# A change to a kernel

A Trainium2 kernel in Tile. Each change is traced through the code before it is run; then its result is given, and at the end why.

## The inputs

From the reference program:

~~~python
D_MODEL = 1024
BATCH = 1
SEQ = 512
DEPTH = 2
GRID_W = 64
NA_HEADS = 16
NA_HEAD_DIM = D_MODEL // NA_HEADS
NA_WIN_H = 8
NA_WIN_W = 16
MLA_HEADS = 16
MLA_Q_LORA = D_MODEL // 4
MLA_KV_LORA = D_MODEL // 8
MLA_NOPE = 64
MLA_ROPE = 32
MLA_V = 64
ROPE_THETA = 10000.0
Q_BLOCK = 128
FFN_DIM = 2816
N_EXPERTS = 8
TOP_K = 2
EXPERT_DIM = 1792
NORM_EPS = 1e-6
kernel_name = "hybrid_na_mla_moe_adaln_encoder"
_drawn_inputs = setup_inputs
def setup_inputs(seed: int = 0) -> dict:
    key = jax.random.key(seed)
    ks = iter(jax.random.split(key, 32))
    n_even = (DEPTH + 1) // 2
    n_odd = DEPTH // 2
    D = D_MODEL
    def nrm(shape, fan_in, mult=1.0):
        return jax.random.normal(next(ks), shape, jnp.float32) * (mult * fan_in ** -0.5)
    return {
        "x": jax.random.normal(next(ks), (BATCH, SEQ, D), jnp.float32),
        "c": jax.random.normal(next(ks), (BATCH, D), jnp.float32),
        "w_ada": nrm((DEPTH, D, 6 * D), D, 0.5),
        "b_ada": 0.02 * jax.random.normal(next(ks), (DEPTH, 6 * D), jnp.float32),
        "na_w_qkv": nrm((n_even, D, 3 * D), D),
        "na_rpb": 0.1 * jax.random.normal(next(ks), (n_even, NA_HEADS, 2 * NA_WIN_H - 1, 2 * NA_WIN_W - 1), jnp.float32),
        "na_w_o": nrm((n_even, D, D), D),
        "ffn_w_gu": nrm((n_even, D, 2 * FFN_DIM), D),
        "ffn_w_down": nrm((n_even, FFN_DIM, D), FFN_DIM),
        "mla_w_down": nrm((n_odd, D, MLA_Q_LORA + MLA_KV_LORA + MLA_ROPE), D),
        "mla_q_norm": 1.0 + 0.01 * jax.random.normal(next(ks), (n_odd, MLA_Q_LORA), jnp.float32),
        "mla_w_uq": nrm((n_odd, MLA_Q_LORA, MLA_HEADS * (MLA_NOPE + MLA_ROPE)), MLA_Q_LORA),
        "mla_kv_norm": 1.0 + 0.01 * jax.random.normal(next(ks), (n_odd, MLA_KV_LORA), jnp.float32),
        "mla_w_ukv": nrm((n_odd, MLA_KV_LORA, MLA_HEADS * (MLA_NOPE + MLA_V)), MLA_KV_LORA),
        "mla_w_o": nrm((n_odd, MLA_HEADS * MLA_V, D), MLA_HEADS * MLA_V),
        "moe_w_router": nrm((n_odd, D, N_EXPERTS), D),
        "moe_w_gu": nrm((n_odd, N_EXPERTS, D, 2 * EXPERT_DIM), D),
        "moe_w_down": nrm((n_odd, N_EXPERTS, EXPERT_DIM, D), EXPERT_DIM),
        "final_norm": 1.0 + 0.01 * jax.random.normal(next(ks), (D,), jnp.float32),
    }
def setup_inputs(seed=0):
    import zlib
    import numpy as np
    out = dict(_drawn_inputs(seed))
    spreads = {}
    factors = {'na_rpb': 5.34, 'mla_q_norm': 8.0, 'mla_kv_norm': 8.0, 'final_norm': 5.825}
    for name, (base, spread) in spreads.items():
        noise = np.random.default_rng([zlib.crc32(name.encode()), seed]).standard_normal(out[name].shape)
        drawn = base * np.exp(spread * noise) if base else spread * noise
        out[name] = __import__('jax').numpy.asarray(drawn.astype(out[name].dtype))
    for name, factor in factors.items():
        out[name] = (out[name] * factor).astype(out[name].dtype)
    return out
~~~

## The kernel

This version passes the check below. Parts that the changes do not touch are left out, as marked.

~~~python
from contextlib import ExitStack
import numpy as np
import concourse.bass as bass
import concourse.tile as tile
from concourse import mybir
from concourse.masks import make_identity
F32 = mybir.dt.float32
F32R = mybir.dt.float32r
I32 = mybir.dt.int32
AF = mybir.ActivationFunctionType
OP = mybir.AluOpType
AX = mybir.AxisListType
ET = mybir.EngineType
PSUM = bass.MemoryType.PSUM
DRAM = bass.MemoryType.DRAM
P = 128
S = 512
D = 1024
KD = D // P
NH = 16
HD = 64
FF = 2816
NE = 8
ED = 1792
CAP = 256
EPS = 1e-6
# ... lines 27 to 38 left out
MANUAL = True
AHEAD = 2
N_FIRST = 2
NKT = 3
MLA_POOL = 2
NQB = 4
FEW = 64
BG = 1, 2, 1, 0, 1, 1
NORM_A, NORM_B = 2, 5
NORM_AT = 4, 6
ALL = slice(0, S)
# ... lines 50 to 55 stand in the diff
        self.dbg = dbg
        pool = lambda name, bufs, **kw: ctx.enter_context(tc.tile_pool(name=name, bufs=bufs, **kw))
        self.consts = pool("consts", 1)
        self.big = pool("big", 3)
        self.rawp = pool("raw", N_RAW)
        self.splitp = pool("split", N_SPLIT)
        self.dram = pool("dram", 1, space=DRAM)
        self.Y = self.dram.tile([(NE - 1) * CAP, D], F32, name="Y")
        self.jobs = []
        self.done = {}
        self.emitted = 0
# ... lines 67 to 71 left out
        self.piece = self.pool_every = 0
    def add_slots(self, pool, n, big, raw_pool, n_raw):
        self.extra = pool
        self.slots = ["split"] * N_SPLIT + ["extra"] * n + ["big"] * big
# ... lines 76 to 79 left out
    def add_split(self, key, srcs, nk, cols, perm=None):
        self.jobs.append(("split", key, srcs, nk, cols, perm))
# ... lines 82 to 84 left out
    def need(self, key, ahead=1):
        while key not in self.done:
            self.emit()
        idx = self.done[key][2]
        n, extra = idx + 1, 0
# ... lines 90 to 96 left out
    def emit(self):
# ... lines 98 to 104 left out
        else:
            _, key, srcs, nk, cols, perm = job
            hi, lo = self.emit_split(srcs, nk, cols, perm, raw=self.loaded.pop(i, None))
            self.done[key] = (hi, lo, i)
    def preload(self, n, limit=None):
        for i in range(self.emitted + len(self.loaded), min(self.emitted + n, limit or len(self.jobs))):
            if self.jobs[i][0] == "adac":
                self.loaded[i] = self.load_ada_cols(*self.jobs[i][1])
            else:
                _, _, srcs, nk, _, _ = self.jobs[i]
                self.loaded[i] = self.load_raw(srcs, nk)
    def raw_tile(self, shape):
        n = int(np.prod(shape[1:]))
# ... lines 118 to 123 left out
        if len(shape) == 3:
            v = v.rearrange("p (a b) -> p a b", a=shape[1])
        return v
    def split_tiles(self, shape, pool=None):
        n = int(np.prod(shape[1:]))
# ... lines 129 to 132 left out
        if kind == "big":
            both = [self.big_split[:, i, 0:n] for i in range(2)]
# ... lines 135 to 137 left out
        return [v.rearrange("p (a b) -> p a b", a=shape[1]) for v in both]
    def load_raw(self, srcs, nk):
        raw = self.raw_tile([P, nk, sum(s.shape[-1] for _, s in srcs)])
        for c0, src in srcs:
            if len(src.shape) == 3:
# ... lines 143 to 145 left out
            self.nc.sync.dma_start(raw[:, :, c0:c0 + src.shape[2]], src)
        return raw
    def emit_split(self, srcs, nk, cols, perm=None, pool=None, raw=None):
# ... lines 149 to 151 left out
        w = raw.shape[-1]
        hi, lo = self.split_tiles([P, nk, cols], pool)
# ... lines 154 to 156 left out
        for _ in self.pieces(hi, lo, raw):
            pass
        return hi, lo
    def pieces(self, hi, lo, raw, early=0):
        nc = self.nc
        step = max(1, 1024 // raw.shape[-1])
        parts = [slice(a, min(raw.shape[1], a + step)) for a in range(0, raw.shape[1], step)]
        if early:
            for c in parts:
                nc.scalar.copy(hi[:, c], raw[:, c])
            yield
        for c in parts:
            if not early:
                nc.scalar.copy(hi[:, c], raw[:, c])
            self.piece += 1
            eng = nc.gpsimd if self.pool_every and self.piece % self.pool_every == 0 else nc.vector
            eng.tensor_tensor(lo[:, c], raw[:, c], hi[:, c].bitcast(F32), op=OP.subtract)
        yield
    def split_steps(self, job, raw):
        _, key, _, nk, cols, _ = job
        hi, lo = self.split_tiles([P, nk, cols])
        self.done[key] = (hi, lo, self.emitted)
        return self.pieces(hi, lo, raw, 1)
    def split_piece(self, hi, lo, src):
        self.nc.scalar.copy(hi, src)
        self.nc.vector.tensor_sub(lo, src, hi.bitcast(F32))
    def emit_ada(self, layer, which, j):
        nc = self.nc
        raw = self.raw_tile([P, 2, D])
        src = self.d["w_ada"][layer, :, which * D:(which + 1) * D].rearrange("(p j) n -> p j n", p=P)
        nc.sync.dma_start(raw, src[:, 2 * j:2 * j + 2, :])
        if j == 0:
            self.ada_acc = self.accp.tile([P, D], F32, name="ada_acc")
        acc = self.ada_acc
        for i in range(2):
# ... lines 192 to 194 left out
            else:
                nc.vector.scalar_tensor_tensor(acc, raw[:, i], c, acc, op0=OP.mult, op1=OP.add)
# ... lines 197 to 201 left out
    def ada_finish(self, acc, layer, which, m0, n):
        nc = self.nc
        for a in range(0, n, 4):
# ... lines 205 to 209 left out
            nc.vector.tensor_reduce(t[:, 0:c], ps[:, 0:c], axis=AX.X, op=OP.add)
            self.ada_add(t[:, 0:c], layer, which, m0 + a)
    def load_ada_cols(self, layer, which, b):
        raw = self.raw_tile([P, KD, 256])
        c0 = which * D + b * 256
        self.nc.sync.dma_start(raw, self.d["w_ada"][layer, :, c0:c0 + 256].rearrange("(p j) n -> p j n", p=P))
# ... lines 216 to 220 left out
        ps = self.mm.tile([P, S], F32, name="ada_ps", tag="mm")
# ... lines 222 to 227 left out
    def ada_columns(self):
        nc = self.nc
        for row, layer, which, b in self.ada_rows:
            ps = self.mm.tile([P, S], F32, name="ada_ps", tag="mm")
            for m in range(2):
                nc.tensor.matmul(ps[:, m:m + 1], row[:, m * P:(m + 1) * P], self.ones[:, 0:1], start=True, stop=True)
            self.ada_add(ps[:, 0:2], layer, which, 2 * b)
        self.ada_rows = []
    def ada_add(self, sums, layer, which, m0):
        c0 = (layer * 6 + which) * KD + m0
        col = self.mod[:, c0:c0 + sums.shape[1]]
        self.nc.vector.scalar_tensor_tensor(col, sums, 1.0 if which in (1, 4) else 0.0, col, op0=OP.add, op1=OP.add)
# ... lines 240 to 242 left out
    def proj(self, hi, lo, m, act_hi, act_lo, nk, cols=P, tok=ALL):
        ps = self.mm.tile([P, S], F32, name="mm", tag="mm")
        for k in range(nk):
            self.step(ps[0:cols], hi, lo, m * P, act_hi, act_lo, k, nk, tok)
        return ps
    def step(self, ps, hi, lo, c0, act_hi, act_lo, k, nk, tok=ALL):
        c = slice(c0, c0 + ps.shape[0])
        self.passes(ps[:, tok], hi[:, k, c], lo[:, k, c], act_hi[k][:, tok], act_lo[k][:, tok], k == 0, k == nk - 1)
    def passes(self, ps, ah, al, bh, bl, first, last):
        nc = self.nc
        nc.tensor.matmul(ps, ah, bh, start=first, stop=False)
        nc.tensor.matmul(ps, ah, bl, start=False, stop=False)
        nc.tensor.matmul(ps, al, bh, start=False, stop=last)
# ... lines 256 to 267 left out
        ps = self.mm.tile([P, S], F32, name="st_ps", tag="mm")
# ... lines 269 to 303 left out
        yield from self.rstd_steps([(acc, D)], eng=nc.vector)
# ... lines 305 to 322 left out
    def residual(self, xT, m, ps, layer, which, tok=ALL):
# ... lines 324 to 346 left out
        for _ in steps:
# ... lines 348 to 355 left out
    def setup(self):
# ... lines 357 to 366 left out
        self.ones = c.tile([P, P], F32, name="ones")
# ... lines 368 to 371 left out
        ps = self.mm.tile([P, S], F32, name="b_ps", tag="mm")
        nc.tensor.transpose(ps[:, 0:96], brow, self.ident[0:96, 0:96])
        nc.vector.tensor_copy(self.mod, ps[:, 0:96])
    def plan(self):
# ... lines 376 to 399 left out
        for g, (f0, f1) in enumerate(self.ffn_groups()):
            for f in range(f0, f1, 2):
                for t in range(2):
                    c0 = t * FF + f * P
# ... lines 404 to 409 left out
        wm = d["mla_w_down"][0]
# ... lines 411 to 445 left out
        if self.dbg is not None and name in self.d:
            self.nc.sync.dma_start(self.d[name], t)
    def na_phase(self):
        nc, tc, d = self.nc, self.tc, self.d
        with ExitStack() as es:
# ... lines 451 to 453 left out
            st = pool("na_static", 1)
# ... lines 455 to 483 left out
            with tc.manual_schedule(), tc.tile_pool(name="na_first", bufs=1, space=PSUM) as ps_f:
# ... lines 485 to 493 left out
                sums = self.x_stats(xT, self.new_big("squares"))
# ... lines 495 to 529 left out
            w2 = pool("na_w2", 2)
# ... lines 531 to 661 left out
    def ffn_phase(self, xT, hH, hL, norm):
        nc, tc = self.nc, self.tc
        with ExitStack() as es:
            pool = lambda name, bufs, **kw: es.enter_context(tc.tile_pool(name=name, bufs=bufs, **kw))
            ap = pool("ffn_a", 10)
            w2 = pool("ffn_w2", 2)
# ... lines 668 to 715 left out
    def mla_phase(self, xT, hH, hL, norm):
        nc, tc, d = self.nc, self.tc, self.d
        scale = 96.0 ** -0.5
        with ExitStack() as es:
            pool = lambda name, bufs, **kw: es.enter_context(tc.tile_pool(name=name, bufs=bufs, **kw))
            st = self.mlap = pool("mla_static", 1)
            w2 = pool("mla_w2", 2)
# ... lines 723 to 738 left out
            def latent(psums, tok):
                accs = [(a, n * P) for a, n in zip(sq, (2, 1))]
                parts = [(0, cq, 0), (0, cq, 1), (1, ckv, 0)]
# ... lines 742 to 764 left out
            XT = self.dram.tile([P, KD, S], F32, name="X2T")
# ... lines 766 to 856 left out
    def moe_plan(self):
        d = self.d
        for e in range(NE):
            wgu, wd = d["moe_w_gu"][0, e], d["moe_w_down"][0, e]
            for j in range(7):
                for t in range(2):
                    rows = wgu[t * 512:(t + 1) * 512]
# ... lines 864 to 868 left out
    def router(self, small, hp, ps_a, ps_b, ps_c, cst):
# ... lines 870 to 927 left out
        def rest(R, C, T, idx0, ps_y):
# ... lines 929 to 948 left out
            V.tensor_tensor(pw, pw, bc(mx, 2, 8), op=OP.mult)
            def chosen(name, val):
                out = small(name, 8)
                V.tensor_tensor(prod, sab, val, op=OP.mult)
                V.tensor_reduce(out, prod.rearrange("p c i e -> p (c i) e"), axis=AX.X, op=OP.add)
# ... lines 954 to 957 left out
            dest, wm, near = small("dest", 8, dt=I32), small("wm", 8), small("near", 8)
            q, r, col = small("q", 8), small("r", 8), small("col", 8)
            V.tensor_scalar(q, place, 128.0, None, op0=OP.is_ge)
            for lim in (256.0, 384.0):
                V.scalar_tensor_tensor(q, place, lim, q, op0=OP.is_ge, op1=OP.add)
            V.scalar_tensor_tensor(r, q, -128.0, place, op0=OP.mult, op1=OP.add)
            V.scalar_tensor_tensor(col, ce, 4.0, q, op0=OP.mult, op1=OP.add)
            yield
            ps = ps_y.tile([P, S], F32, name="y", tag="y")
            for t in range(4):
                nc.tensor.matmul(ps[:, 0:1], onehot[:, t].bitcast(F32), tokid[:, t:t + 1], start=t == 0, stop=t == 3)
            V.tensor_scalar(idx0[:, 1:2], ps[:, 0:1], -1.0, 0.0, op0=OP.add, op1=OP.max)
            yield
            R, C = (x.rearrange("p (n c) -> p n c", n=8) for x in (R, C))
            W = T[:, 256:272].rearrange("p (n c) -> p n c", n=8)
            here = iota[:, 4 * (NE - 1):4 * (NE - 1) + 2]
            for n in range(8):
                nc.gpsimd.tensor_scalar(R[:, n], iota, r[:, n:n + 1], None, op0=OP.is_equal)
                nc.gpsimd.tensor_scalar(C[:, n], iota[:, 0:32], col[:, n:n + 1], tokid[:, n % 4:n % 4 + 1], op0=OP.is_equal, op1=OP.mult)
                nc.gpsimd.tensor_scalar(W[:, n], here, col[:, n:n + 1], w[:, n:n + 1], op0=OP.is_equal, op1=OP.mult)
            yield
            ps = ps_y.tile([P, S], F32, name="y", tag="y")
            for n in range(8):
                nc.tensor.matmul(ps[:, 0:32], R[:, n].bitcast(F32), C[:, n].bitcast(F32), start=n == 0, stop=n == 7)
            for n in range(8):
                nc.tensor.matmul(ps[:, 32:34], R[:, n].bitcast(F32), W[:, n], start=n == 0, stop=n == 7)
            tab, idx, w_row = small("tab", 32), small("idx", 32, dt=I32), small("w_row", 2)
            V.tensor_scalar(tab, ps[:, 0:32], -1.0, None, op0=OP.add)
            V.tensor_scalar(idx, tab, 0.0, None, op0=OP.max)
            V.tensor_copy(w_row, ps[:, 32:34])
            yield
            V.scalar_tensor_tensor(wm, place, float(CAP), w, op0=OP.is_lt, op1=OP.mult)
            V.scalar_tensor_tensor(wm, ce, NE - 1.0, wm, op0=OP.is_lt, op1=OP.mult)
            V.tensor_scalar(near, place, CAP - 1.0, None, op0=OP.min)
            V.scalar_tensor_tensor(near, ce, float(CAP), near, op0=OP.mult, op1=OP.add)
            V.tensor_scalar(dest, near, (NE - 1.0) * CAP - 1.0, None, op0=OP.min)
            self.rt = dict(idx=idx, tab=tab, dest=dest, wm=wm, w=w, r=r, col=col, w_row=w_row)
            yield
        return logits, first_rows, rest
    def moe_phase(self, xT, oH, oL):
        nc, tc, d = self.nc, self.tc, self.d
        with ExitStack() as es:
            pool = lambda name, bufs, **kw: es.enter_context(tc.tile_pool(name=name, bufs=bufs, **kw))
            early = pool("moe_early", 1, side="right")
            HT = self.dram.tile([S, D], F32, name="HT")
            XT = self.dram.tile([S, D], F32, name="XT")
            self.GF = self.dram.tile([1, D], F32, name="GF")
            Y = self.Y
            cst = early.tile([P, 204], F32, name="cst")
            nc.scalar.dma_start(cst, d["moe_const"][:, P:])
            small = lambda name, *shape, dt=F32: early.tile([P, *shape], dt, name=name)
            idx0, cnt = small("idx0", 2, dt=I32), small("cnt", 9, dt=I32)
            with ExitStack() as hs:
# ... lines 1011 to 1014 left out
                h_tok = hp.tile([P, 4, D], F32, name="h_tok")
                onehot = hp.tile([P, 4, P], F32, name="onehot")
                gf = hp.tile([1, D], F32, name="gf")
                nc.scalar.dma_start(gf, d["b_ada"][1:2, 5 * D:6 * D])
                logits, first_rows, rest = self.router(small, hp, *(ps_r.tile([P, S], F32, name=n) for n in ("ra", "rb", "rc")), cst)
# ... lines 1020 to 1035 left out
                for _ in norm(HALVES[1]):
                    pass
                first_rows(onehot, idx0, cnt)
# ... lines 1039 to 1041 left out
                for h in range(2):
                    ps = self.mm.tile([P, S], F32, name="ada_ps", tag="mm")
                    nc.tensor.matmul(ps, self.ones, self.ada_acc[:, h * S:(h + 1) * S], start=True, stop=True)
# ... lines 1045 to 1048 left out
            st = pool("moe_static", 1)
            w1 = pool("moe_w1", 1)
            w2 = pool("moe_w2", 2)
            ps_gu = pool("moe_gu", 2, space=PSUM)
            ps_y = pool("moe_y", 2, space=PSUM)
            ps_t = pool("moe_t", 1, space=PSUM)
            ps_1 = pool("moe_1", 1, space=PSUM)
            second = [ps_1.tile([P, S], F32, name=f"second{i}") for i in range(2)]
# ... lines 1057 to 1060 left out
            A = st.tile([P, 14, 512], F32R, name="a")
            xb1 = st.tile([P, D], F32, name="xb1")
            act1 = st.tile([P, 256], F32, name="act1")
            up1 = st.tile([FEW, 256], F32, name="up1")
            he_all, self.big_split = (self.big.tile([P, *n], F32R, name=w, tag="big") for w, n in (("he", (KD, 512)), ("hilo", (2, 2048))))
            self.big_raw = self.big.tile([P, 2, 2048], F32, name="raws", tag="big")
            x_tok = self.big_raw.rearrange("p a (b c) -> p (a b) c", b=2)
            def gather(out, table, i, column):
                nc.gpsimd.indirect_dma_start(out=out, out_offset=None, in_=table,
                                             in_offset=bass.IndirectOffsetOnAxis(ap=i[:, column:column + 1], axis=0))
            def rows_tile():
                return w1.tile([P, D], F32, name="xb")
# ... lines 1073 to 1079 left out
            def store_part(x, ks, b, ps, n=P):
                src = ps[:, 0:(ks.stop - ks.start) * n].rearrange("p (k t) -> p k t", t=n)
                self.split_piece(part(x, ks, b, 0, n), part(x, ks, b, 1, n), src)
            def rows0(he, t, h, b=0, ps=None):
# ... lines 1084 to 1086 left out
                store_part(he, slice(4 * h, 4 * h + 4), b, ps)
            def rows1(he, spare):
                for h, ps in enumerate((tp1, spare)):
                    turn_rows(ps, xb1, h)
                    store_part(he, slice(4 * h, 4 * h + 4), 1, ps)
            def rows1_few(he, spare):
                for h, ps in enumerate((tp1, spare)):
                    for k in range(4):
                        c = (4 * h + k) * P
                        nc.tensor.transpose(ps[:, k * FEW:(k + 1) * FEW], xb1[0:FEW, c:c + P], self.ident[0:FEW, 0:FEW])
                    store_part(he, slice(4 * h, 4 * h + 4), 1, ps, FEW)
            def passes(ps, xh, xl, wh, wl, first, last):
                nc.tensor.matmul(ps, xh, wh, start=first, stop=False)
                nc.tensor.matmul(ps, xh, wl, start=False, stop=False)
                nc.tensor.matmul(ps, xl, wh, start=False, stop=last)
# ... lines 1102 to 1111 left out
            def store_turn(A, j, b, ps):
                store_part(A, slice(2 * j, 2 * j + 2), b, ps)
            def down(ps, A, b, i, w, cols=ALL):
                out = ps[:, cols]
                for k in range(4 * i, min(14, 4 * i + 4)):
                    x = [part(A, k, b, z) for z in range(2)]
                    passes(out, x[0], x[1], w[0][:, k - 4 * i, cols], w[1][:, k - 4 * i, cols], k == 0, k == 13)
            def out_rows(e, n, b, ps):
                yo = w2.tile([P, S], F32, name="yo")
                nc.scalar.copy(yo, ps)
                r0 = e * CAP + b * P
                nc.gpsimd.dma_start(Y[r0:r0 + P, n * S:(n + 1) * S], yo)
            def act_tile():
                return w2.tile([P, 256], F32, name="act0")
# ... lines 1126 to 1129 left out
            def few_swiglu(ps):
                a = act1[0:FEW]
                for c, t in enumerate((a, up1)):
                    nc.scalar.copy(t, ps[FEW:P, c * 256:(c + 1) * 256])
                for c, t in enumerate((a, up1)):
# ... lines 1135 to 1137 left out
            def few_turn():
                for i in range(2):
                    nc.tensor.transpose(tp1[:, i * FEW:(i + 1) * FEW], act1[0:FEW, i * P:(i + 1) * P], self.ident[0:FEW, 0:FEW])
            def few_store(A, j):
                store_part(A, slice(2 * j, 2 * j + 2), 1, tp1, FEW)
            def few_out(e, n, ps):
                gs = w2.tile([P, S], F32, name="yo")[0:FEW]
                nc.scalar.copy(gs, ps[FEW:P])
                nc.vector.tensor_add(gs, ps[0:FEW], gs)
                r0 = e * CAP + P
# ... lines 1148 to 1156 stand in the diff
                    R = act1[:, 0:P]
                    for n in range(8):
                        nc.vector.tensor_scalar(R, iota, self.rt["r"][:, n:n + 1], None, op0=OP.is_equal)
                        nc.vector.tensor_scalar(C, iota[:, 0:32], self.rt["col"][:, n:n + 1], self.rt["w"][:, n:n + 1], op0=OP.is_equal, op1=OP.mult)
                        nc.tensor.matmul(ps[:, 0:32], R, C, start=n == 0, stop=n == 7)
                    nc.vector.tensor_copy(tab2[0][:, 1], far(ps[:, 0:32]))
                    nc.vector.tensor_copy(tab2[1], tab2[0])
                    cur = tab2[0]
                    io = op.tile([P, 2], I32, name="io")
                    oh = self.big_split[:, 0, 0:2 * S].rearrange("p (b t) -> p b t", b=2)
                    with tc.For_i(0, NE, 1) as e:
                        ew = lambda name: d[name][0, bass.ds(e, 1)]
                        nc.vector.tensor_scalar(io, cur[:, 0, 0], 0.0, None, op0=OP.max)
                        he = he_all
                        for b in range(2):
                            t = rows_tile()
                            gather(t, HT, io, b)
                            for i in range(4):
                                nc.vector.tensor_scalar(oh[:, b, i * P:(i + 1) * P], iota, float(i * P), cur[:, 0, 0, b:b + 1], op0=OP.add, op1=OP.is_equal)
                            for h in range(2):
                                rows0(he, t, h, b)
                        for j in range(7):
                            pss = [ps_gu.tile([P, S], F32, name="gu", tag="gu") for _ in range(2)]
                            for t in range(2):
                                rows = ew("moe_w_gu")[:, t * 512:(t + 1) * 512]
                                w = self.emit_split([(h * 256, rows[:, :, h * ED + j * 256:h * ED + (j + 1) * 256]) for h in range(2)],
# ... lines 1183 to 1185 left out
                            for b in range(2):
# ... lines 1187 to 1190 left out
                                store_turn(A, j, b, ps)
                        for n in range(2):
                            pss = [ps_y.tile([P, S], F32, name="y", tag="y") for _ in range(2)]
                            for i in range(4):
                                k0, k1 = 4 * i, min(14, 4 * i + 4)
                                w = self.emit_split([(0, ew("moe_w_down")[:, k0 * P:k1 * P, n * S:(n + 1) * S])], k1 - k0, 512, pool=self.extra)
                                for b in range(2):
                                    down(pss[b], A, b, i, w)
                            yo = []
                            for b in range(2):
                                t = w2.tile([P, S], F32, name="yo")
                                nc.vector.tensor_scalar_mul(t, pss[b], cur[:, 1, 0, b:b + 1])
                                yo.append(t)
                            for i in range(4):
                                ps = ps_gu.tile([P, S], F32, name="gu", tag="gu")
                                for b in range(2):
                                    nc.tensor.matmul(ps, oh[:, b, i * P:(i + 1) * P].bitcast(F32), yo[b], start=b == 0, stop=b == 1)
                                t = rows_tile()
                                nc.vector.tensor_mul(t[:, 0:S], ps, gf_row[:, n * S:(n + 1) * S])
                                xs = x_tok[:, i, n * S:(n + 1) * S]
# ... lines 1211 to 1219 stand in the diff
                with tc.If(n > P):
                    if few is None:
                        many()
                    else:
                        with tc.If(n > P + FEW) as wide:
                            many()
                        with wide.Else():
                            few()
            def second_rows(n, he, few_too, spare):
                second_block(n, lambda: rows1(he, spare), (lambda: rows1_few(he, spare)) if few_too else None)
            steps = [(e, s) for e in range(NE) for s in range(11)]
# ... lines 1231 to 1244 left out
            xb0 = rows_tile()
            gather(xb0, HT, idx0, 0)
            scratch = A[:, 10:13].rearrange("p a b -> p (a b)")
            tail = rest(scratch[:, 0:1024], scratch[:, 1024:1280], w2.tile([P, S], F32, name="yo"), idx0, ps_y)
            next(tail)
            for i in range(4):
                for h in range(2):
                    ps = ps_gu.tile([P, S], F32, name="gu", tag="gu")
                    turned(ps, xT, i, h)
                    nc.scalar.copy(x_tok[:, i, h * S:(h + 1) * S], ps)
            next(tail)
            with tc.If(n_next > P):
                gather(xb1, HT, idx0, 1)
            next(tail)
            he_next = he_all
            rows0(he_next, xb0, 0)
# ... lines 1261 to 1276 stand in the diff
                n, g = divmod(s - 7, 2)
                ws = [self.done[k][0:2] for k in step_jobs(i)]
                if s == 0:
                    n_reg, he = n_next, he_next
                    act0 = None
                if s == (3 if e == 0 else 1) and e < last:
                    n_next = count(e + 1)
                    xb0 = rows_tile()
                    gather(xb0, HT, idx, 4 * (e + 1))
                    with tc.If(n_next > P):
                        gather(xb1, HT, idx, 4 * (e + 1) + 1)
                owe = lambda *f: pend.append(f)
                if s < 7 or g == 0:
                    second.reverse()
                    ps1 = second[0]
                parts = [ALL] if e < last or s < 9 else HALVES if s == 9 else HALVES[0:1]
                if s < 7:
                    ps = ps_gu.tile([P, S], F32, name="gu", tag="gu")
                    for t in range(2):
                        gate_up(ps, he, 0, t, ws[t])
                    flush()
                    pend_reg, pend_few = n_reg, e < last
                    prev, act0 = act0, act_tile()
# ... lines 1300 to 1310 stand in the diff
                    ps = ps_t.tile([P, S], F32, name="tp", tag="tp")
                    turn(prev, ps)
                    store_turn(A, s - 1, 0, ps)
                    owe(lambda A=A, j=s - 1: store_turn(A, j, 1, tp1), lambda A=A, j=s - 1: few_store(A, j))
                if s < 7:
                    owe(lambda ps=ps1: swiglu(act1, ps), lambda ps=ps1: few_swiglu(ps))
                def many():
                    for t in range(2):
                        if s < 7:
                            gate_up(ps1, he, 1, t, ws[t])
                    if s >= 7:
                        for ps, cols in zip(second, parts):
                            for t in range(2):
                                down(ps, A, 1, 2 * g + t, ws[t], cols)
                    if prev is not None:
                        turn(act1, tp1)
                def few():
                    for t in range(2):
                        if s < 7:
                            few_rows(ps1, he, ws[t], 4 * t, 4 * t + 4, KD)
                        else:
                            k0 = 8 * g + 4 * t
                            few_rows(ps1, A, ws[t], k0, min(14, k0 + 4), 14)
                    if prev is not None:
                        few_turn()
                if i == 0:
                    second_rows(n_reg, he, True, second[1])
                second_block(n_reg, many, few if e < last else None)
                if s >= 7 and g == 1 and e < last:
                    out_rows(e, n, 0, py)
# ... lines 1341 to 1390 stand in the diff
                    if s in (7, 8):
                        rows0(he_next, xb0, s - 7, ps=ps_gu.tile([P, S], F32, name="gu", tag="gu"))
                    if s == 9:
                        second_rows(n_next, he_next, e + 1 < last, second[1])
                emit_to(2 * i + POST)
                if i == 0:
                    for t in range(4):
                        nc.scalar.dma_start(XT[t * P:(t + 1) * P], x_tok[:, t])
                if 1 <= i < 3:
                    next(tail)
                if i == 2:
# ... lines 1402 to 1441 stand in the diff
        k.plan()
        with ExitStack() as mm:
            k.mm_stack = mm
            k.mm = mm.enter_context(tc.tile_pool(name="mm", bufs=3, space=PSUM))
            k.accp = mm.enter_context(tc.tile_pool(name="acc", bufs=1))
            k.stat = mm.enter_context(tc.tile_pool(name="stat", bufs=1))
            k.stat2 = mm.enter_context(tc.tile_pool(name="stat2", bufs=3))
            state = k.na_phase()
            if dbg == "na":
                return
# ... lines 1452 to 1464 left out
def na_masks():
# ... lines 1466 to 1469 left out
    for v, b in enumerate((0, 1, 3)):
# ... lines 1471 to 1476 left out
def rope_table():
# ... lines 1478 to 1483 left out
    scale = 96.0 ** -0.5
    return np.concatenate([cos, sin, -scale * cos, -scale * sin], 0).astype(np.float32)
# ... lines 1486 to 1506 left out
def kernel(**inputs):
# ... lines 1508 to 1511 left out
    for name, a in host_inputs(inputs).items():
        arrays[f"in_{name}_dram"] = a
        aps[name] = nc.dram_tensor(f"in_{name}_dram", a.shape, mybir.dt.from_np(a.dtype), kind="ExternalInput").ap()
    aps["out"] = nc.dram_tensor("out_0_dram", (S, D), F32, kind="ExternalOutput").ap()
# ... lines 1516 to 1522 left out
~~~

## The check

Each version is built for the chip and then run in the instruction-level simulator with its race detector on. The run must end, and the outputs must be finite and agree with the reference within bounds. A version can fail by a data race, a semaphore race, a deadlock, NaN or inf, wrong values, a read of memory that it has not written, or a refusal by the build. The simulator fills memory that was never written with NaN and refuses most reads of bytes that still belong to an earlier tile. Tile gives a tile its slot at its first write; tiles of one tag take their slots in the order in which the code first writes them, while other ready work may be reordered; a deadlock over slots is found when the kernel is built.

## Change 1, to the kernel above

~~~diff
--- before.py
+++ after.py
@@ -50,6 +50,8 @@
 HALVES = slice(0, S // 2), slice(S // 2, S)
 PRE, POST = 4, 6
 PIECES = slice(0, S), slice(S, S + 256), slice(S + 256, D)
+ADDS = {2: (0, 1), 3: (2, 3), 4: (4, 5), 5: (6,), 6: (7,)}
+FETCH = {1: (0, 1), 2: (2, 3), 3: (4, 5), 4: (6,), 5: (7,)}
 class Kernel:
     def __init__(self, ctx, tc, d, dbg=None):
         self.ctx, self.tc, self.nc, self.d = ctx, tc, tc.nc, d
@@ -1148,9 +1150,13 @@
                 nc.gpsimd.dma_start(Y[r0:r0 + FEW, n * S:(n + 1) * S], gs)
             def overflow():
                 iota, tokid = cst[:, 0:128], cst[:, 128:132]
+                for b in range(2):
+                    to_tokens(XT, xr, b)
+                for t in range(4):
+                    nc.scalar.dma_start(x_tok[:, t], XT[t * P:(t + 1) * P])
                 with tc.tile_pool(name="over", bufs=1, side="right") as op:
-                    C = op.tile([P, 32], F32, name="C")
-                    tab2 = [op.tile([P, 2, NE, 2], F32, name=f"tab2{i}") for i in range(2)]
+                    C = xb1[:, 0:32]
+                    tab2 = [xb1[:, 32 * i:32 * i + 32].rearrange("p (z e q) -> p z e q", z=2, e=NE) for i in (1, 2)]
                     far = lambda t: t.rearrange("p (e q) -> p e q", q=4)[:, :, 2:4]
                     nc.vector.tensor_copy(tab2[0][:, 0], far(self.rt["tab"]))
                     ps = ps_t.tile([P, S], F32, name="tp", tag="tp")
@@ -1211,9 +1217,9 @@
                                 nc.vector.tensor_add(xs, xs, t[:, 0:S])
                         nc.vector.tensor_copy(cur[:, :, 0:NE - 1], tab2[1][:, :, 1:NE])
                         nc.vector.tensor_copy(tab2[1], cur)
-                for i in range(4):
-                    for n in range(3):
-                        self.square_sum(x_tok, w2, ssq, n, i)
+                token_sums()
+                read[1] = rows_tile()
+                tokens_out()
             def count(e):
                 return nc.values_load(cnt[0:1, e:e + 1], engines=[ET.PE, ET.Activation, ET.DVE, ET.Pool, ET.SP], min_val=0, max_val=S)
             def second_block(n, many, few):
@@ -1261,16 +1267,54 @@
             rows0(he_next, xb0, 1, ps=ps_y.tile([P, S], F32, name="y", tag="y"))
             pend = []
             pend_reg, pend_few = None, False
-            ssq = st.tile([P, 6, 4], F32, name="ssq")
+            ssq, rss = st.tile([P, 6, 4], F32, name="ssq"), st.tile([P, 2, 6], F32, name="rss")
+            spot = st.tile([P, 2], I32, name="spot")
             def flush():
                 if pend:
                     second_block(pend_reg, lambda: [f[0]() for f in pend], (lambda: [f[1]() for f in pend]) if pend_few else None)
                     pend.clear()
-            def weigh(cols, ps, b=0):
-                for b, p in enumerate(ps, b):
-                    t = w2.tile([P, S], F32, name="yo")[:, cols]
-                    nc.vector.scalar_tensor_tensor(t, p[:, cols], self.rt["w_row"][:, b:b + 1], gf_row[:, n * S:(n + 1) * S][:, cols], op0=OP.mult, op1=OP.mult)
-                    self.split_piece(yl[:, n, b, 0, cols], yl[:, n, b, 1, cols], t)
+            def rstd_of(sums, v, y, z):
+                nc.vector.scalar_tensor_tensor(v, sums[0], EPS, sums[1], op0=OP.add, op1=OP.add)
+                for x in sums[2:]:
+                    nc.vector.tensor_add(v, v, x)
+                nc.scalar.activation(z, v, AF.Sqrt)
+                nc.vector.reciprocal(y, z)
+                nc.vector.scalar_tensor_tensor(z, y, -0.5, y, op0=OP.mult, op1=OP.mult)
+                nc.vector.tensor_mul(z, z, v)
+                nc.vector.scalar_tensor_tensor(y, z, 1.5, y, op0=OP.add, op1=OP.mult)
+            def square_sum(x, out):
+                t = w2.tile([P, S], F32, name="yo")[:, 0:x.shape[-1]]
+                nc.scalar.activation(t, x, AF.Square, scale=D ** -0.5, accum_out=out)
+            def token_sums():
+                for t in range(4):
+                    for h in range(2):
+                        square_sum(x_tok[:, t, h * S:(h + 1) * S], ssq[:, h, t:t + 1])
+            def tokens_out():
+                y = ssq[:, 3]
+                rstd_of([ssq[:, 0], ssq[:, 1]], ssq[:, 2], y, ssq[:, 4])
+                for t in range(4):
+                    out = read[t % 2]
+                    nc.vector.scalar_tensor_tensor(out, x_tok[:, t], y[:, t:t + 1], fn_row, op0=OP.mult, op1=OP.mult)
+                    nc.sync.dma_start(d["out"][t * P:(t + 1) * P], out)
+            def to_tokens(table, rows, b):
+                nc.gpsimd.indirect_dma_start(out=table, out_offset=bass.IndirectOffsetOnAxis(ap=spot[:, b:b + 1], axis=0),
+                                             in_=rows[:, b], in_offset=None, bounds_check=S - 1, oob_is_err=False)
+            def rows_add(b, ps, cols, c0, n=0):
+                c = slice(c0 + cols.start, c0 + cols.stop)
+                t = w2.tile([P, S], F32, name="yo")[:, cols]
+                nc.vector.scalar_tensor_tensor(t, ps[:, cols], self.rt["w_row"][:, b:b + 1], gf_row[:, c], op0=OP.mult, op1=OP.mult)
+                nc.vector.tensor_add(xr[:, b, c], xr[:, b, c], t)
+                square_sum(xr[:, b, c], rss[:, b, n:n + 1])
+            def rows_out(b):
+                rstd_of([rss[:, b, n:n + 1] for n in range(2 + b)], *(rss[:, b, n:n + 1] for n in range(3, 6)))
+                y = rss[:, b, 4:5]
+                if b:
+                    nc.scalar.mul(xg[:, 1, 0:S], xg[:, 1, 0:S], y)
+                    nc.vector.scalar_tensor_tensor(xg[:, 1, PIECES[2]], xr[:, 1, PIECES[2]], y, fn_row[:, PIECES[2]], op0=OP.mult, op1=OP.mult)
+                    nc.vector.tensor_scalar_mul(xg[:, 1, PIECES[1]], xg[:, 1, PIECES[1]], y)
+                else:
+                    nc.scalar.mul(xg[:, 0], xg[:, 0], y)
+                to_tokens(d["out"], xg, b)
             last = NE - 1
             for i, (e, s) in enumerate(steps):
                 emit_to(2 * i + PRE)
@@ -1300,11 +1344,9 @@
                     swiglu(act0, ps)
                 else:
                     if g == 0:
-                        pys = [ps_y.tile([P, S], F32, name="y", tag="y") for _ in parts]
-                        py = pys[0]
-                    for b, cols in enumerate(parts):
-                        for t in range(2):
-                            down(pys[b], A, 0, 2 * g + t, ws[t], cols)
+                        py = ps_y.tile([P, S], F32, name="y", tag="y")
+                    for t in range(2):
+                        down(py, A, 0, 2 * g + t, ws[t])
                     flush()
                     prev = act0 if s == 7 else None
                 if prev is not None:
@@ -1341,50 +1383,57 @@
                     owe(lambda e=e, n=n, ps=ps1: out_rows(e, n, 1, ps), lambda e=e, n=n, ps=ps1: few_out(e, n, ps))
                 if e == last:
                     if s == 0:
+                        n_max = nc.values_load(cnt[0:1, 8:9], min_val=0, max_val=S)
                         turns.close()
                         late = pool("moe_late", 1)
                         self.raw_slots = [self.rawp]
                         gf_row = late.tile([P, D], F32, name="gf_row")
                         fn_row = late.tile([P, D], F32, name="fn_row")
+                        xr, xg = (late.tile([P, 2, D], F32, name=n) for n in ("xr", "xg"))
                         x_tok = self.big_raw.rearrange("p a (b c) -> p (a b) c", b=2)
                         nc.scalar.dma_start(gf_row, self.GF.broadcast_to([P, D]))
                         nc.scalar.dma_start(fn_row, d["final_norm"].rearrange("(o n) -> o n", o=1).broadcast_to([P, D]))
                         for t in range(4):
                             nc.scalar.dma_start(x_tok[:, t], XT[t * P:(t + 1) * P])
-                        oh = rows_tile().rearrange("p (b t) -> p b t", b=2).bitcast(F32R)
-                        for b in range(2):
-                            for c in range(4):
-                                nc.vector.tensor_scalar(oh[:, b, c * P:(c + 1) * P], cst[:, 0:128], float(c * P),
-                                                        tab[:, 4 * last + b:4 * last + b + 1], op0=OP.add, op1=OP.is_equal)
+                        read = [xb1, rows_tile()]
+                        tab_e = tab[:, 4 * last:4 * last + 2]
+                        nc.vector.tensor_scalar(spot, tab_e, 0.0, 2.0 * S, op0=OP.is_lt, op1=OP.mult)
+                        nc.vector.tensor_tensor(spot, spot, tab_e, op=OP.add)
                     if s == 5:
                         self.turn_no %= len(self.slots)
                         self.slots.remove("big")
-                    if 1 < s <= 9:
-                        c = s - 2
-                        xs = x_tok[:, c % 4]
-                        nc.vector.scalar_tensor_tensor(xb1, xb1, wm[:, c:c + 1], gf_row, op0=OP.mult, op1=OP.mult)
-                        nc.vector.tensor_add(xs, xs, xb1)
-                    if 1 <= s < 9:
-                        gather(xb1, Y, dest, s - 1)
+                    for c in ADDS.get(s, ()):
+                        xs, r = x_tok[:, c % 4], read[c % 2]
+                        nc.vector.scalar_tensor_tensor(r, r, wm[:, c:c + 1], gf_row, op0=OP.mult, op1=OP.mult)
+                        nc.gpsimd.tensor_tensor(xs, xs, r, op=OP.add)
+                        if c >= 4:
+                            nc.scalar.dma_start(XT[c % 4 * P:(c % 4 + 1) * P], xs)
+                    for c in FETCH.get(s, ()):
+                        gather(read[c % 2], Y, dest, c)
+                    if s == 7:
+                        for b in range(2):
+                            gather(xr[:, b], XT, idx, 4 * last + b)
+                        nc.scalar.activation(ssq[:, 5, 0:1], self.ones[:, 0:1], AF.Sqrt)
+                        token_sums()
                     if s == 8:
-                        yl = self.big_split.rearrange("p a (b c d) -> p a b c d", b=2, c=2)
-                        nc.scalar.activation(ssq[:, 5, 0:1], self.ones[:, 0:1], AF.Sqrt)
-                    if s == 8:
-                        weigh(ALL, (py, ps1))
+                        rows_add(0, py, ALL, 0)
+                        rows_add(1, ps1, ALL, 0)
+                        for b in range(2):
+                            nc.gpsimd.tensor_tensor(xg[:, b, 0:S], xr[:, b, 0:S], fn_row[:, 0:S], op=OP.mult)
                     if s == 9:
-                        self.last_rows(0, ALL, oh, yl, x_tok, ps_gu, w2, ssq)
+                        tokens_out()
                     if s == 10:
-                        weigh(HALVES[0], (py, ps1))
-                        cols = HALVES[1]
-                        for t in range(2):
-                            down(pys[1], A, 0, 2 * g + t, ws[t], cols)
-                        weigh(cols, pys[1:])
-                        self.last_rows(1, HALVES[0], oh, yl, x_tok, ps_gu, w2, ssq)
+                        rows_add(0, py, ALL, S, 1)
+                        nc.vector.tensor_mul(xg[:, 0, S:D], xr[:, 0, S:D], fn_row[:, S:D])
+                        rows_out(0)
+                        rows_add(1, second[0], HALVES[0], S, 1)
+                        c = PIECES[1]
+                        nc.vector.tensor_mul(xg[:, 1, c], xr[:, 1, c], fn_row[:, c])
                         with tc.If(n_reg > P):
                             for t in range(2):
-                                down(second[1], A, 1, 2 * g + t, ws[t], cols)
-                        weigh(cols, second[1:], 1)
-                        self.last_rows(2, cols, oh, yl, x_tok, ps_gu, w2, ssq)
+                                down(second[1], A, 1, 2 * g + t, ws[t], HALVES[1])
+                        rows_add(1, second[1], HALVES[1], S, 2)
+                        rows_out(1)
                 if s >= 7 and e < last:
                     if s == 7:
                         he_next = he_all
@@ -1402,40 +1451,8 @@
                     idx, dest, wm, tab = (self.rt[n] for n in ("idx", "dest", "wm", "tab"))
             flush()
             order.close()
-            n_max = nc.values_load(cnt[0:1, 8:9], min_val=0, max_val=S)
-            v, y, z = (ssq[:, a] for a in range(3, 6))
-            def final_rstd():
-                nc.vector.scalar_tensor_tensor(v, ssq[:, 0], EPS, ssq[:, 1], op0=OP.add, op1=OP.add)
-                nc.vector.tensor_add(v, v, ssq[:, 2])
-                nc.scalar.activation(z, v, AF.Sqrt)
-                nc.vector.reciprocal(y, z)
-                nc.vector.scalar_tensor_tensor(z, y, -0.5, y, op0=OP.mult, op1=OP.mult)
-                nc.vector.tensor_mul(z, z, v)
-                nc.vector.scalar_tensor_tensor(y, z, 1.5, y, op0=OP.add, op1=OP.mult)
-            with tc.If(n_max > CAP) as many_rows:
+            with tc.If(n_max > CAP):
                 overflow()
-                final_rstd()
-            with many_rows.Else():
-                final_rstd()
-            for i in range(4):
-                for h in range(2):
-                    c = slice(h * S, (h + 1) * S)
-                    nc.vector.scalar_tensor_tensor(x_tok[:, i, c], x_tok[:, i, c], y[:, i:i + 1], fn_row[:, c], op0=OP.mult, op1=OP.mult)
-                    (nc.sync if h else nc.scalar).dma_start(d["out"][i * P:(i + 1) * P, c], x_tok[:, i, c])
-    def last_rows(self, piece, cols, oh, yl, x_tok, ps_gu, w2, ssq):
-        nc = self.nc
-        for i in range(4):
-            ps = ps_gu.tile([P, S], F32, name="gu", tag="gu")[:, cols]
-            for b in range(2):
-                for z in range(2):
-                    nc.tensor.matmul(ps, oh[:, b, i * P:(i + 1) * P], yl[:, piece > 0, b, z, cols], start=b == 0 and z == 0, stop=b == 1 and z == 1)
-            xs = x_tok[:, i, PIECES[piece]]
-            nc.vector.tensor_add(xs, xs, ps)
-            self.square_sum(x_tok, w2, ssq, piece, i)
-    def square_sum(self, x_tok, w2, ssq, n, i):
-        cols = PIECES[n]
-        t = w2.tile([P, S], F32, name="yo")[:, 0:cols.stop - cols.start]
-        self.nc.scalar.activation(t, x_tok[:, i, cols], AF.Square, scale=D ** -0.5, accum_out=ssq[:, n, i:i + 1])
 def hybrid_kernel(tc, d, dbg=None):
     with ExitStack() as ctx:
         k = Kernel(ctx, tc, d, dbg)
~~~

### Trace

**Step 1. The hunks in order.**
- Module: adds `ADDS` and `FETCH`, schedules for gathers of `Y` through `read[c % 2]`.
- `overflow` start: scatters `xr` into `XT` and reloads `x_tok`; `C` and `tab2` become views of `xb1`.
- `overflow` end: `token_sums`, a new `read[1]`, `tokens_out`.
- Helpers: adds `rss` [P,2,6] and `spot` [P,2] I32, plus `rstd_of`, `square_sum`, `to_tokens`, `rows_add`, `rows_out`; `weigh` goes.
- Main step: a single `py` replaces `pys`, and `down` covers all columns.
- Last expert: loads `n_max` early; adds `xr` and `xg` [P,2,D] in `moe_late`; the one-hot scatter becomes a gather from `XT` and a scatter to `d["out"]`.
- Tail: the final norm, `last_rows` and the old `square_sum` go.

**Step 2. Fetch and add schedule.** Adds run before fetches in each step.
- s=1 fetches c=0,1 into `xb1` and the `xb` tile.
- s=2 adds 0,1, then fetches 2,3. s=3 adds 2,3, then fetches 4,5.
- s=4 adds 4,5 and fetches 6. s=5 adds 6 and fetches 7. s=6 adds 7.

No buffer is overwritten before its add, and all eight columns occur once. `if c >= 4` stores token tiles 0,1 at s=4, 2 at s=5 and 3 at s=6, each after both of its adds. `XT` therefore holds the sum of experts 0 to 6 before the s=7 gather.

**Step 3. Are `xb1` and the single `xb` slot free?** The last use of `xb0` is `rows0(he_next, xb0, s - 7, ...)` at e=6, s=8. The last use of `xb1` is `second_rows` at e=6, s=9. The next gathers into `xb0` are guarded by `e < last`. The first write to the new slot is at s=1, after those readers, so no slot cycle forms with those readers. The last deferred `out_rows` of e=6 is flushed during s=0 of e=7, before the first fetch of `Y`.

**Step 4. Is `XT` ordered?** `XT` is a tile from `self.dram`. Its stores go on the scalar queue and its gather on gpsimd. The Trainium skill's DMA page says a shared queue does not order dependent DMAs, so a completion wait is required. Because `XT` is a tile, the dependency tracking supplies that wait. The s=0 loads of `XT` feed `x_tok`, whose adds feed the stores, so the write-after-read also follows from data.

**Step 5. `spot` values.** `tab` is the token number, or -1 for an empty place. For an empty place, `is_lt` gives 1, times 1024, plus -1, giving 1023. That exceeds `bounds_check=S - 1` = 511, and `oob_is_err=False` skips it. A real token gives 0 plus its index. The ALU is fp32 and these integers are exact. One expert holds a token at most once, so in-range indices are unique, as the DMA page demands of a scatter. The gather uses `idx`, clamped to 0, so the empty rows of `xr` receive the finite row 0.

**Step 6. PSUM for the last expert.** At s=7 and 8, `py` accumulates k=0..13 for columns 0:512. At s=9 a new `py` begins with k==0, and s=10 finishes k==13. For block 1, s=9 reverses `second` and writes `second[0]` columns 0:256 and `second[1]` columns 256:512. At s=10, `many` continues `second[0]`, and the later `tc.If` continues `second[1]` with k 8..13. Those are two separate [P,512] fp32 tiles, each 2 KiB, so one start flag does not clear the other's bits. `rows_add(1, ps1, ALL, 0)` at s=8 is issued before s=9 reuses that bank, and tile tracking holds that reuse. No group loses its partial sum.

**Step 7. What if n_reg ≤ 128?** Block 1 then reads old contents of `second`, multiplied by `w_row[:, 1]`, which is zero for empty places. The previous `weigh` read the same tiles at the same points. Lines 1057 to 1060, which may initialise them, are left out. The result rows are not scattered, since every `spot` in column 1 is out of bounds.

**Step 8. Column slices and norms.** `rows_add` with c0=0 and ALL covers 0:512. With c0=S it covers 512:1024 for b=0, and 512:768 plus 768:1024 for b=1, matching `PIECES[1]` and `PIECES[2]`. `rstd_of` reads rss 0,1 for b=0 and 0,1,2 for b=1, all written first: n=0 at s=8, n=1 and n=2 at s=10. Scratch is rss 3,4,5, and y is index 4, the one `rows_out` reads. The square scale of D^-0.5 gives the mean, EPS is added once, and the Newton step is the removed formula. `token_sums` needs only ssq 0 and 1, and the dropped ssq 2 becomes v.

**Step 9. Is each piece of `xg` written before it is scaled?** For b=0, 0:512 is written at s=8 on gpsimd and 512:1024 at s=10, then `nc.scalar.mul(xg[:, 0], ...)` scales both. For b=1, 0:512 comes from s=8, 512:768 from the vector multiply, and 768:1024 is made with y directly. All operands are SBUF, so gpsimd touches no PSUM. The skill's ScalarE page allows scale as a [128,1] pointer operand, which suits `y`.

**Step 10. Two writers of `d["out"]`.** `tokens_out` at s=9 writes all 512 rows by sync. `rows_out(0)` and `rows_out(1)` at s=10 scatter over some of them from gpsimd. The final value needs the scatter to land later. The skill says different queues give no order, so only a tracked write-after-write dependency gives it. `d["out"]` is a kernel tensor, not a pool tile. The per-instruction hook follows WAW by access history, and a scatter must count as touching the whole table. The printed lines show no manual dependency, so this order rests on tracking alone.

**Step 11. Overflow.** `to_tokens(XT, xr, b)` puts the finished last-expert rows into `XT`. `rows_out` never changes `xr`. The reload gives `x_tok` every contribution below `CAP`. `C` is `xb1` 0:32 and `tab2` is 32:64 and 64:96, which are disjoint; the loop body uses `rows_tile()`, not `xb1`. After the loop, `read[1] = rows_tile()` replaces a handle whose slot the loop reused, and `xb1` is free for output. The closures' names `read`, `xr`, `spot` and `fn_row` are bound before the call.

**Step 12. Space and registers.** `xr` and `xg` add 16 KiB per partition after `turns.close()`. The pool sizes are left out, so the total cannot be formed. `n_max` lives longer, but its column of `cnt` was loaded before too, and all engines still hold it.

**Step 13. Weighing.** Schedules, indices, slices and accumulation groups all close. What remains is the `d["out"]` write order (a race if untracked) and the space for 16 KiB (a refusal if short). The riskiest new access is the scatter `to_tokens(d["out"], xg, b)` over the rows of `nc.sync.dma_start(d["out"][t * P:(t + 1) * P], out)`. It is closed by tracked WAW on `d["out"]`, with `bounds_check=S - 1` limiting its rows. The forecast is a pass.

Verdict before the run: it passes the check (chance of passing: 75 in 100).

### Result

The version passed the check.

## Why change 1 passed

A near version deadlocked:

~~~text
DeadlockException: Deadlock detected!
Tile xb_17683 (needed by I-17670, BassTileLoopBlock from kernel.py::1173) is waiting for a slot of tag 'xb' (without tag= or offset=, a tile's tag is its name) of pool 'moe_w1' (bufs=1); all of that tag's slots are held by xb_16724.
If the tiles on a line above must be live at the same time, raise bufs= for their tag or give some of them another tag.
  line 1532, in kernel: with tile.TileContext(nc) as tc:
~~~

From that version to this one:

~~~diff
--- before.py
+++ after.py
@@ -1219,4 +1219,5 @@
                         nc.vector.tensor_copy(tab2[1], cur)
                 token_sums()
+                read[1] = rows_tile()
                 tokens_out()
             def count(e):
~~~

Pool `moe_w1` has `bufs=1`, so tag `xb` has one slot. At e=7, s=0 `read = [xb1, rows_tile()]` creates a tile of that tag, and its first write, the gather of c=1 at s=1, takes the slot. `tokens_out` writes `read[t % 2]`, so t=1 and t=3 use that tile.

The easiest break is in `overflow()`. Its `For_i` body calls `t = rows_tile()`, which needs the slot, and `tokens_out()` runs again after the loop. A tile is released only after all its accessors. Without the rebinding, the s=0 tile has an accessor behind the loop. The loop waits for the slot, and the release waits for code behind the loop.

The near version's message shows this: `xb_17683`, needed by a `BassTileLoopBlock`, waits while `xb_16724` holds the slot. The message names no Python handle; that `xb_16724` is the s=0 `read[1]` is likely, and the single differing line supports it.

`read[1] = rows_tile()` gives the output a fresh tile after the loop. The old one's last accessor is then the `tokens_out()` at s=9, before the loop. Before the change, `overflow` ended in square sums and the final scaling wrote `x_tok` in place, so no `xb` tile spanned the loop.

The deciding rule is release after all accessors, from the Tile description, with `bufs=1` from the message.

On a chip. No chip run of this version is shown, and a pass in the simulator leaves that open.

The trace in hindsight. The forecast was right. Step 11 touched the deciding line, "replaces a handle whose slot the loop reused", but never said that without it the build deadlocks. Step 13 ranked the `d["out"]` scatter riskiest instead.

False, step 11: "the loop body uses `rows_tile()`, not `xb1`". The body reads `cur`, which is `tab2[0]`, a view of `xb1` columns 32:64, and it copies through `tab2[1]`, columns 64:96.

Step 10's "Two writers" omits a third: `tokens_out()` inside `overflow`, after both scatters.

The pass settles the build's space doubt of step 12 and, in the simulator only, the write order of step 10. Steps 7 and 12 leaned on left-out lines; "all engines still hold it" is a guess about the default of `values_load`.

To carry over. When a handle from a one-slot tag is kept in a list and used both before and after a loop whose body allocates that tag, check that the old tile has no accessor left behind the loop, for example, where the next use writes the tile, by rebinding the handle to a new tile before that use.
